# Sharing the write-back of the normalised, modulated activations between the Vector and Scalar engines, with new PSUM banks for layer 1's transposes

A Trainium2 kernel in raw Bass, reviewed for correctness before it was run.

## The reference

~~~python
import math
import jax, jax.numpy as jnp
from jax import lax
import numpy as np
D_MODEL = 1024
BATCH = 1
SEQ = 256
DEPTH = 2
HY_WIDTH = 768
HY_EMB = 33
HY_FFN = 64
HY_FAST_DECAY_PCT = 0.3
HY_SLOW_DECAY_PCT = 1.5
HY_TARGET = 1e-2
HEAD_DIM = 64
ATT_GROUPS = ((128, 1), (512, 4), (2048, 16))
HEADS_PER_GROUP = 4
N_HEADS = HEADS_PER_GROUP * len(ATT_GROUPS)
ATT_WIDTH = N_HEADS * HEAD_DIM
ATT_OUT = HEADS_PER_GROUP * HEAD_DIM
ROPE_THETA = 10000.0
N_BRANCHES = 2
IN_SPLITS = (3 * HY_WIDTH, ATT_WIDTH, ATT_WIDTH, ATT_WIDTH, D_MODEL, D_MODEL)
IN_COLS = sum(IN_SPLITS)
N_EXPERTS = 16
N_GROUPS = 4
EXPERTS_PER_GROUP = N_EXPERTS // N_GROUPS
TOP_K = 2
D_EXPERT = 512
NORM_EPS = 1e-6
MASK_VALUE = -1e30
kernel_name = "hybrid_hyena_dilated_attn_grouped_moe_encoder"
def rms_norm(x, g):
    xf = x.astype(jnp.float32)
    y = xf * lax.rsqrt(jnp.mean(xf * xf, axis=-1, keepdims=True) + NORM_EPS)
    return (y * g.astype(jnp.float32)).astype(x.dtype)
def modulate(h, shift, scale):
    return h * (1 + scale[:, None, :]) + shift[:, None, :]
def short_conv(u, w, b):
    L = u.shape[1]
    up = jnp.pad(u, ((0, 0), (1, 1), (0, 0)))
    return up[:, :L] * w[0] + up[:, 1:L + 1] * w[1] + up[:, 2:] * w[2] + b
def hyena_filters(L, w1, b1, w2, b2, w3, b3, w4, freq):
    f32 = jnp.float32
    t = jnp.linspace(0.0, 1.0, L, dtype=f32)[:, None]
    bands = (HY_EMB - 1) // 2
    w = 2.0 * math.pi * jnp.arange(L, dtype=f32)[:, None] / L
    f = jnp.linspace(1e-4, bands - 1, bands, dtype=f32)[None, :]
    z = jnp.concatenate([t, jnp.cos(f * w), -jnp.sin(f * w)], axis=-1)
    fr = freq.astype(f32)
    h = jnp.sin(fr * (z @ w1.astype(f32) + b1.astype(f32)))
    h = jnp.sin(fr * (h @ w2.astype(f32) + b2.astype(f32)))
    h = jnp.sin(fr * (h @ w3.astype(f32) + b3.astype(f32)))
    k = (h @ w4.astype(f32)).reshape(L, 2, HY_WIDTH)
    max_decay = math.log(HY_TARGET) / HY_FAST_DECAY_PCT
    min_decay = math.log(HY_TARGET) / HY_SLOW_DECAY_PCT
    deltas = jnp.linspace(min_decay, max_decay, HY_WIDTH, dtype=f32)
    decay = jnp.exp(-t * jnp.abs(deltas)[None, :])
    k = k * decay[:, None, :]
    return k[:, 0], k[:, 1]
def bidir_long_conv(z, k_fwd, k_bwd):
    L, C = k_fwd.shape
    kern = jnp.concatenate([k_fwd, jnp.zeros((1, C), jnp.float32), k_bwd[:0:-1]], axis=0)
    kf = jnp.fft.rfft(kern, axis=0)
    zf = jnp.fft.rfft(z.astype(jnp.float32), n=2 * L, axis=1)
    y = jnp.fft.irfft(zf * kf[None], n=2 * L, axis=1)[:, :L]
    return y.astype(z.dtype)
def hyena_mixer(u, w_sc, b_sc, w1, b1, w2, b2, w3, b3, w4, freq, hy_bias):
    L = u.shape[1]
    u = short_conv(u, w_sc, b_sc)
    x0, x1, v = jnp.split(u, 3, axis=-1)
    zv = v * x1
    k_fwd, k_bwd = hyena_filters(L, w1, b1, w2, b2, w3, b3, w4, freq)
    y = bidir_long_conv(zv, k_fwd, k_bwd) + zv * hy_bias
    return y * x0
def rope(x, pos):
    half = HEAD_DIM // 2
    inv = ROPE_THETA ** (-jnp.arange(half, dtype=jnp.float32) / half)
    ang = pos.astype(jnp.float32)[:, None] * inv[None, :]
    cos = jnp.cos(ang)[None, :, None, :]
    sin = jnp.sin(ang)[None, :, None, :]
    xf = x.astype(jnp.float32)
    a, b = xf[..., :half], xf[..., half:]
    return jnp.concatenate([a * cos - b * sin, b * cos + a * sin], axis=-1).astype(x.dtype)
def dilated_band_attention(q, k, v, dil, radius):
    B, L, H, Dh = q.shape
    Ls = L // dil
    nb = -(-Ls // radius)
    Lp = nb * radius
    def strided(t):
        return t.reshape(B, Ls, dil, H, Dh).transpose(0, 2, 3, 1, 4)
    pad4 = ((0, 0), (0, 0), (0, 0))
    qs = jnp.pad(strided(q), pad4 + ((0, Lp - Ls), (0, 0))).reshape(B, dil, H, nb, radius, Dh)
    kp = jnp.pad(strided(k), pad4 + ((radius, Lp - Ls + radius), (0, 0))).reshape(B, dil, H, nb + 2, radius, Dh)
    vp = jnp.pad(strided(v), pad4 + ((radius, Lp - Ls + radius), (0, 0))).reshape(B, dil, H, nb + 2, radius, Dh)
    def band(t):
        return jnp.concatenate([t[:, :, :, 0:nb], t[:, :, :, 1:nb + 1], t[:, :, :, 2:nb + 2]], axis=4)
    kb, vb = band(kp), band(vp)
    s = jnp.einsum('bghnqd,bghnkd->bghnqk', qs, kb, preferred_element_type=jnp.float32) * (Dh ** -0.5)
    blk = jnp.arange(nb)[:, None] * radius
    qpos = blk + jnp.arange(radius)[None, :]
    kpos = blk - radius + jnp.arange(3 * radius)[None, :]
    mask = ((jnp.abs(qpos[:, :, None] - kpos[:, None, :]) <= radius)
            & (kpos[:, None, :] >= 0) & (kpos[:, None, :] < Ls))
    s = jnp.where(mask, s, MASK_VALUE)
    m = jnp.max(s, axis=-1, keepdims=True)
    p = jnp.where(mask, jnp.exp(s - m), 0.0)
    den = jnp.maximum(jnp.sum(p, axis=-1, keepdims=True), 1e-30)
    o = jnp.einsum('bghnqk,bghnkd->bghnqd', (p / den).astype(v.dtype), vb)
    lse = (m + jnp.log(den))[..., 0]
    o = o.reshape(B, dil, H, Lp, Dh)[:, :, :, :Ls].transpose(0, 3, 1, 2, 4).reshape(B, L, H, Dh)
    lse = lse.reshape(B, dil, H, Lp)[:, :, :, :Ls].transpose(0, 3, 1, 2).reshape(B, L, H)
    return o, lse
def dilated_attention_mixer(q, k, v):
    B, L = q.shape[:2]
    outs, lses = [], []
    for g, (win, dil) in enumerate(ATT_GROUPS):
        sl = slice(g * HEADS_PER_GROUP, (g + 1) * HEADS_PER_GROUP)
        o, l = dilated_band_attention(q[:, :, sl], k[:, :, sl], v[:, :, sl], dil, win // (2 * dil))
        outs.append(o)
        lses.append(l)
    alpha = jax.nn.softmax(jnp.stack(lses, axis=0), axis=0)
    o = jnp.sum(alpha[..., None].astype(q.dtype) * jnp.stack(outs, axis=0), axis=0)
    return o.reshape(B, L, ATT_OUT)
def grouped_moe(h, router_w, router_bias, w1, w3, w2):
    B, L, D = h.shape
    t = h.reshape(B * L, D)
    scores = jax.nn.sigmoid(jnp.matmul(t, router_w, preferred_element_type=jnp.float32))
    biased = scores + router_bias.astype(jnp.float32)
    grp = biased.reshape(-1, N_GROUPS, EXPERTS_PER_GROUP)
    grp_score = jnp.sum(lax.top_k(grp, TOP_K)[0], axis=-1)
    sel = jnp.argmax(grp_score, axis=-1)
    in_grp = jnp.arange(N_GROUPS)[None, :] == sel[:, None]
    masked = jnp.where(in_grp[:, :, None], grp, MASK_VALUE).reshape(-1, N_EXPERTS)
    _, idx = lax.top_k(masked, TOP_K)
    wts = jnp.take_along_axis(scores, idx, axis=-1)
    wts = wts / jnp.sum(wts, axis=-1, keepdims=True)
    gates = jnp.sum(jax.nn.one_hot(idx, N_EXPERTS, dtype=jnp.float32) * wts[..., None], axis=1)
    gates = gates.astype(t.dtype)
    y = jnp.zeros_like(t)
    for e in range(N_EXPERTS):
        a = jax.nn.silu(t @ w1[e]) * (t @ w3[e])
        y = y + gates[:, e:e + 1] * (a @ w2[e])
    return y.reshape(B, L, D)
def setup_inputs(seed: int = 0) -> dict:
    key = jax.random.key(seed)
    ks = iter(jax.random.split(key, 32))
    def nrm(shape, scale):
        return jax.random.normal(next(ks), shape, jnp.float32) * scale
    D, E, F = D_MODEL, N_EXPERTS, D_EXPERT
    C3 = 3 * HY_WIDTH
    return {
        "x": nrm((BATCH, SEQ, D), 1.0),
        "c": nrm((BATCH, D), 1.0),
        "norm1_g": 1.0 + nrm((DEPTH, D), 0.02),
        "norm2_g": 1.0 + nrm((DEPTH, D), 0.02),
        "w_ada": nrm((DEPTH, D, 6 * D), D ** -0.5),
        "b_ada": nrm((DEPTH, 6 * D), 0.02),
        "w_in": nrm((DEPTH, D, IN_COLS), D ** -0.5),
        "w_sc": nrm((DEPTH, 3, C3), 3 ** -0.5),
        "b_sc": nrm((DEPTH, C3), 0.02),
        "hf_w1": nrm((DEPTH, HY_EMB, HY_FFN), HY_EMB ** -0.5),
        "hf_b1": nrm((DEPTH, HY_FFN), 0.1),
        "hf_w2": nrm((DEPTH, HY_FFN, HY_FFN), HY_FFN ** -0.5),
        "hf_b2": nrm((DEPTH, HY_FFN), 0.1),
        "hf_w3": nrm((DEPTH, HY_FFN, HY_FFN), HY_FFN ** -0.5),
        "hf_b3": nrm((DEPTH, HY_FFN), 0.1),
        "hf_w4": nrm((DEPTH, HY_FFN, 2 * HY_WIDTH), 0.01),
        "hf_freq": 1.0 + nrm((DEPTH, HY_FFN), 0.01),
        "hy_bias": nrm((DEPTH, HY_WIDTH), 0.5),
        "w_br_h": nrm((DEPTH, HY_WIDTH, D), HY_WIDTH ** -0.5),
        "w_br_a": nrm((DEPTH, ATT_OUT, D), ATT_OUT ** -0.5),
        "w_out": nrm((DEPTH, D, D), D ** -0.5),
        "router_w": nrm((D, E), D ** -0.5),
        "router_bias": nrm((E,), 0.01),
        "moe_w1": nrm((DEPTH, E, D, F), D ** -0.5),
        "moe_w3": nrm((DEPTH, E, D, F), D ** -0.5),
        "moe_w2": nrm((DEPTH, E, F, D), F ** -0.5),
        "final_g": 1.0 + nrm((D,), 0.02),
    }
def reference(x, c, norm1_g, norm2_g, w_ada, b_ada, w_in, w_sc, b_sc,
              hf_w1, hf_b1, hf_w2, hf_b2, hf_w3, hf_b3, hf_w4, hf_freq, hy_bias,
              w_br_h, w_br_a, w_out, router_w, router_bias, moe_w1, moe_w3, moe_w2, final_g):
    B, L, D = x.shape
    pos = jnp.arange(L)
    split_idx = [int(v) for v in np.cumsum(IN_SPLITS)[:-1]]
    c_act = jax.nn.silu(c)
    for i in range(DEPTH):
        mod = c_act @ w_ada[i] + b_ada[i]
        sh1, sc1, g1, sh2, sc2, g2 = jnp.split(mod, 6, axis=-1)
        h = modulate(rms_norm(x, norm1_g[i]), sh1, sc1)
        proj = h @ w_in[i]
        u_hy, q, k, v, gate_hy, gate_at = jnp.split(proj, split_idx, axis=-1)
        y_hy = hyena_mixer(u_hy, w_sc[i], b_sc[i], hf_w1[i], hf_b1[i], hf_w2[i], hf_b2[i],
                           hf_w3[i], hf_b3[i], hf_w4[i], hf_freq[i], hy_bias[i])
        q = rope(q.reshape(B, L, N_HEADS, HEAD_DIM), pos)
        k = rope(k.reshape(B, L, N_HEADS, HEAD_DIM), pos)
        v = v.reshape(B, L, N_HEADS, HEAD_DIM)
        y_at = dilated_attention_mixer(q, k, v)
        merged = (jax.nn.sigmoid(gate_hy) * (y_hy @ w_br_h[i])
                  + jax.nn.sigmoid(gate_at) * (y_at @ w_br_a[i]))
        x = x + g1[:, None, :] * (merged @ w_out[i])
        h = modulate(rms_norm(x, norm2_g[i]), sh2, sc2)
        x = x + g2[:, None, :] * grouped_moe(h, router_w, router_bias, moe_w1[i], moe_w3[i], moe_w2[i])
    return rms_norm(x, final_g)
_drawn_inputs = setup_inputs
def setup_inputs(seed=0):
    import zlib
    import numpy as np
    out = dict(_drawn_inputs(seed))
    spreads = {}
    factors = {'hf_freq': 8.0, 'final_g': 2.796}
    for name, (base, spread) in spreads.items():
        noise = np.random.default_rng([zlib.crc32(name.encode()), seed]).standard_normal(out[name].shape)
        drawn = base * np.exp(spread * noise) if base else spread * noise
        out[name] = __import__('jax').numpy.asarray(drawn.astype(out[name].dtype))
    for name, factor in factors.items():
        out[name] = (out[name] * factor).astype(out[name].dtype)
    return out
~~~

## The kernel before

This version passed the check below.

Parts that the change does not touch are left out, as marked.

~~~python
from collections import deque
from contextlib import ExitStack
import numpy as np
import concourse.bass as bass
from concourse import mybir
F32 = mybir.dt.float32
I32 = mybir.dt.int32
ALU = mybir.AluOpType
ACT = mybir.ActivationFunctionType
AX = mybir.AxisListType
P = 128
D = 1024
SEQ = 256
DEPTH = 2
NT = SEQ // P
ND = D // P
HY = 768
NH_CH = HY // P
NSC = 3 * NH_CH
EMB = 33
FFN = 64
HD = 64
HALF = HD // 2
GROUPS = 3
HPG = 4
HEADS = GROUPS * HPG
GW = HPG * HD
RADIUS = 64
DILATION = (1, 4, 16)
CLASSES = DILATION[1]
CLASS = SEQ // CLASSES
KEYS = SEQ + 2 * CLASS
UNITS = NT * HPG
NE = 16
NG = 4
EPG = NE // NG
TOP_K = 2
FE = 512
NF = FE // P
EPS = 1e-6
NEG = -1e30
FIXED = ((0, NE - 1), (1, NE - 2))
FIRST = FIXED[0]
CAP_FIRST = 64
RANKED = NE - 2 * len(FIXED)
PLAN = (((0, 3), (11, 1)), ((2, 2), (8, 1), (9, 1)), ((1, 3), (10, 1)), ((3, 2), (6, 1), (7, 1)), ((4, 2), (5, 2)))
STEPS = len(FIXED) + len(PLAN)
RANKS = [()] * len(FIXED) + [tuple(r for r, _ in step) for step in PLAN]
TILES = [(0, 0, 1, 1)] * len(FIXED) + [tuple(e for e, (_, n) in enumerate(step) for _ in range(n)) for step in PLAN]
MOE = [(s, m, e) for s in range(STEPS) for m in range(3) for e in range(max(TILES[s]) + 1)]
TURNS = 2
W = 512
HW2 = HY // 2
TAPS = SEQ + 1
FOLD = P + 1
SCALE = HD ** -0.5
N_ADA = 6 * D // W
IN_A = 9
N_EARLY = 4
N_LATE = 10
FILTER_C = 5
TAPS_STEP, SPECTRA_STEP = 3, 5
RING = 6
EXTRA = 2 * RING
TABLE, TAIL, ROWS = EXTRA + 4, EXTRA + 5, EXTRA + 6
LAST = {(0, EXTRA): 3, (0, EXTRA + 1): 3, (0, EXTRA + 2): 1, (0, EXTRA + 3): 1, (1, EXTRA + 2): 3, (1, EXTRA + 3): 3}
C_ID = 0
C_ONE = C_ID + P
C_T = C_ONE + P
C_CT = C_T + 2 * NT
C_ST = C_CT + NT * P
C_IC = C_ST + NT * P
C_NYQ = C_IC + NT * FOLD
C_IS = C_NYQ + FOLD
C_COS = C_IS + NT * FOLD
C_SIN = C_COS + SEQ
C_MASK = C_SIN + 2 * SEQ
C_TRI = C_MASK + NT * KEYS
C_IOTA = C_TRI + P
C_DESC = C_IOTA + P
C_STEP = C_DESC + NE
C_BASE = C_STEP + STEPS
C_CAP = C_BASE + NE
C_RBASE = C_CAP + NE
C_RCAP = C_RBASE + NE
C_UP = C_RCAP + NE
C_TWO = C_UP + EPG * EPG
C_ONCE = C_TWO + EPG
C_FOLD = C_ONCE + EPG
C_ALL = C_FOLD + NE
R_N1 = 0
R_WSC = R_N1 + ND
R_BSC = R_WSC + 3 * NSC
R_HYB = R_BSC + NSC
R_ALL = R_HYB + NH_CH
INV2PI = float(np.float32(1.0 / (2.0 * np.pi)))
MAGIC = 1.5 * 2.0 ** 23
N_MLP = 6
N_REST = 3
N_SMALL = 5 * DEPTH + 2
TWOPI_HI = 6.28125
TWOPI_LO = float(2.0 * np.pi - 6.28125)
PI_SAFE = 3.1415925
def constants():
# ... lines 105 to 125 left out
    tab[:, C_COS:C_COS + SEQ] = np.tile(np.cos(ang), (P // HALF, 1))
    tab[:, C_SIN:C_SIN + SEQ] = -np.tile(np.sin(ang), (P // HALF, 1))
    tab[:, C_SIN + SEQ:C_SIN + 2 * SEQ] = np.tile(np.sin(ang), (P // HALF, 1))
# ... lines 129 to 167 left out
def trunk_kernel(nc, t, out):
    with ExitStack() as ctx:
        def sb(name, shape, dt=F32):
            return ctx.enter_context(nc.sbuf_tensor(name, shape, dt))
        def sem(name):
            return ctx.enter_context(nc.semaphore(name))
# ... lines 174 to 179 left out
        LATE = 2 * 8 * W
# ... lines 181 to 197 left out
        KX = hy[:, 4 * HY:5 * HY]
# ... lines 199 to 233 left out
        AREA = 6656
# ... lines 235 to 270 left out
        cut[0] = 0
        hg = hT[:, :, 0:P]
        sel = region(NT * P).rearrange("p (t s) -> p t s", t=NT)
        selg = [region(NT * P).rearrange("p (t s) -> p t s", t=NT) for _ in range(2)]
# ... lines 275 to 304 left out
        gscore, grank, chosen = [region(NT * NG).rearrange("p (t g) -> p t g", t=NT) for _ in range(3)]
        xT = hT[:, :, :].rearrange("p k n -> p (k n)").rearrange("p (t k s) -> p t k s", t=NT, k=ND)
        def row(i, tt):
            a = rt_at + (i * NT + tt) * NE
            return area[:, a:a + NE + 4]
        fing = g1b
        def hw4(l, b, n):
# ... lines 312 to 314 left out
            if (b, n) == (1, 1):
                return hT[rows, 0:HW2 // P, P:SEQ]
            return ((rates, vec_rows), (attended,))[b][n][rows, 0:HW2]
        bank = [ctx.enter_context(nc.psum_tensor(f"bank{i}", [P, 512], F32)) for i in range(8)]
# ... lines 319 to 357 left out
        a_chain = sem("a_chain")
        p_c = sem("p_c")
        v_c = sem("v_c")
        a_c = sem("a_c")
        p_vec = sem("p_vec")
        p_hv = sem("p_hv")
        v_vec = sem("v_vec")
        v_ada = sem("v_ada")
        p_mod = sem("p_mod")
        v_mod = sem("v_mod")
        v_A1 = sem("v_A1")
        v_A2 = sem("v_A2")
        p_fil = sem("p_fil")
        v_fu = sem("v_fu")
        a_fh = sem("a_fh")
        p_kt = sem("p_kt")
        v_kt = sem("v_kt")
        p_ks = sem("p_ks")
        a_ks = sem("a_ks")
        v_kx = sem("v_kx")
        a_sq = sem("a_sq")
        v_xn = sem("v_xn")
        p_tr = sem("p_tr")
        v_hT = sem("v_hT")
        p_u = sem("p_u")
        a_u = sem("a_u")
        v_u = sem("v_u")
        v_fold = sem("v_fold")
        p_qk = sem("p_qk")
        v_qk = sem("v_qk")
        p_v = sem("p_v")
        a_v = sem("a_v")
        p_s = sem("p_s")
        v_s = sem("v_s")
        a_p = sem("a_p")
        v_p = sem("v_p")
        p_pt = sem("p_pt")
        a_pt = sem("a_pt")
        p_o = sem("p_o")
        a_yat = sem("a_yat")
        p_zt = sem("p_zt")
        a_zt = sem("a_zt")
        p_z = sem("p_z")
        v_z = sem("v_z")
        p_y = sem("p_y")
        v_y = sem("v_y")
        p_gate = sem("p_gate")
        a_gate = sem("a_gate")
        p_br = sem("p_br")
# ... lines 407 to 472 left out
        def place_blocks():
            landings = [0] * len(halves)
            free = [(u, None) for u in range(EXTRA)]
            for key in loads:
                L, kind, b, half = key
                if kind == "moe":
# ... lines 479 to 485 left out
                    u, old = free.pop(0)
                    while (L, u) in LAST and b[0] > LAST[L, u]:
                        u, old = free.pop(0)
                    plan[key] = halves[u], u, landings[u] + 16, [old]
                    free.append((u, key))
                else:
                    at = {u: i for i, (u, _) in enumerate(free)}
                    r = min((r for r in range(RING) if 2 * r in at and 2 * r + 1 in at),
                            key=lambda r: max(at[2 * r], at[2 * r + 1]))
                    olds = [free[at[2 * r + h]][1] for h in range(2)]
# ... lines 496 to 504 left out
        def released(L, kind, b, half):
            if kind == "ada":
                return (p_ada, b + 1) if L == 0 and b < N_EARLY else (v_ada, L * N_ADA + b + 1)
            if kind == "next":
                return v_ada, (L + 1) * N_ADA + b + 1
# ... lines 510 to 525 left out
        def acc(L, n):
            if N_EARLY <= n < N_LATE:
                return acc_main[n % 2]
            return (acc_next if L or n >= N_LATE else acc_start)[n % 2]
        def rate_bank(l, n):
            return filter_bank(l, n) if l else bank[1 + n]
        def spectra_after(L, c):
            u = 2 * (c - FILTER_C)
            return range(u, u + 2) if L == 0 and c >= FILTER_C and u < 8 else ()
        def taps_after(L, c):
            return range(4 + 2 * c, 6 + 2 * c) if L == 0 and c < 2 else ()
        def nyquist_after(L, c):
            return L == 0 and c == FILTER_C + 4
        def taps_in(L, s, spot):
            return range(4 * spot, 4 * spot + 4) if L + 1 < DEPTH and s == TAPS_STEP else ()
        def spectra_in(L, s, spot):
            return range(4 * spot, 4 * spot + 4) if L + 1 < DEPTH and s == SPECTRA_STEP else ()
# ... lines 543 to 554 left out
        def _(sp):
# ... lines 556 to 561 left out
            for L, kind, b, half in loads:
# ... lines 563 to 585 left out
                elif kind == "moe":
                    s, m, e = b
                    if (m, e, half) == (0, 0, 0) and s >= len(FIXED):
                        if s == len(FIXED):
                            sp.wait_ge(v_order, L + 1)
# ... lines 591 to 610 left out
        def _(pool):
# ... lines 612 to 625 left out
            for L in range(DEPTH):
# ... lines 627 to 642 left out
                for j in range(4):
                    half = slice(64 * (j % 2), 64 * (j % 2) + 64)
                    pool.dma_start(modT[half, (3 + j // 2) * ND:(4 + j // 2) * ND],
                                   mod_rows[32 * j:32 * j + 1, :].rearrange("a (p k) -> a p k", k=ND)).then_inc(s_gbias, 16)
                if L + 1 < DEPTH:
# ... lines 648 to 660 left out
        def _(pe):
            def mm(dst, lhsT, rhs, start, stop):
                return pe.matmul(dst, lhsT, rhs, start=start, stop=stop, skip_group_check=True)
            def keep_clock(b, n):
                for _ in range(n):
                    mm(bank[b][:, 0:2 * P], ident, cst[:, C_ID:C_ID + 2 * P], True, True)
            def keep_clock_short(b, n):
                for _ in range(n):
                    mm(bank[b][:, 0:P], ident, ident, True, True)
            for L in range(DEPTH):
# ... lines 671 to 684 left out
                            pe.wait_ge(a_ks, 8)
                        mm(bank[7 if n < N_LATE else 1][:, :], ones, part, True, True).then_inc(p_mod, 1)
                    elif n // 2 in (3, 4):
                        j = 32 * (n - 6)
                        mm(bank[6][j:j + 32, :], ones[:, 0:32], part, True, True).then_inc(p_mod, 1)
                    else:
                        for j in range(4):
                            last = mm(bank[0 if l else 6][:, n * 4 + j:n * 4 + j + 1], part[:, j * P:(j + 1) * P],
                                      ones[:, 0:1], True, True)
                        last.then_inc(p_mod, 1)
                def ada(n):
                    w = block_of("ada", n)
                    if n >= 1:
                        pe.wait_ge(v_ada, n)
                    for h in range(2):
                        for j in range(4):
                            k = h * 4 + j
                            last = mm(bank[4][32 * j:32 * j + 32, :], cpad[:, k, :], w[:, k, :], h == 0, h == 1)
                    last.then_inc(p_ada, 1)
                def transposes_to_h():
                    pe.wait_ge(v_xn, L + 1)
                    pe.wait_ge(a_xn1, L + 1)
                    for k in range(ND):
                        for tt in range(NT):
                            last = pe.transpose(bank[k // 2][:, (k % 2) * SEQ + tt * P:(k % 2) * SEQ + (tt + 1) * P],
                                                xn[:, tt, k * P:(k + 1) * P], ident)
                        if k % 2:
                            last.then_inc(p_tr, 1)
                def rates_to_all(l):
                    if l == 0:
                        pe.wait_ge(s_rates, 16 * 2)
                    for n in range(2):
                        last = mm(rate_bank(l, n)[:, 0:HW2], ones[32 * n:32 * n + 1, :], rates[32 * n:32 * n + 1, :],
                                  True, True)
                    last.then_inc(p_fil, 1)
                def taps(u, l):
                    if u == 0:
                        pe.wait_ge(a_fh, 3)
                        pe.wait_ge(s_taps, (1, 5)[l] * 16)
                        pe.wait_ge(a_dec, 8 * l + (1, 8)[l])
                    b, lt, n = u // (2 * NT), u // 2 % NT, u % 2
                    if u >= 2:
                        pe.wait_ge(v_kt, l * 12 + u - 1)
                    first = (0, FOLD)[lt] if b == 0 else (1, P)[lt]
                    dst = filter_bank(l, n)[:, 0:HW2]
                    if (l, b, n) == (1, 1, 1):
                        dst = dst.rearrange("p (a f) -> p a f", f=P)
                    mm(dst, fh[l * FFN:(l + 1) * FFN, first:first + P], hw4(l, b, n), True, True).then_inc(p_kt, 1)
                def spectrum(u, l):
# ... lines 734 to 741 left out
                if L == 0:
# ... lines 743 to 745 left out
                    mm(bank[7][:, 0:TAPS], hw1[:, :, :].rearrange("k l n -> k (l n)"), zpos[0:EMB, :], True, True)\
                        .then_inc(p_fil, 1)
                    keep_clock(3, 3)
                    pe.wait_ge(s_c, 16)
                    pe.transpose(bank[0][:, 0:ND], crow, ident[0:ND, 0:ND]).then_inc(p_c, 1)
                    pe.wait_ge(s_mlp23, 16 * 2)
                    for s, w in ((1, hw2), (2, hw3)):
# ... lines 753 to 757 left out
                        last.then_inc(p_fil, 1)
                        keep_clock(3, 4)
                    rates_to_all(0)
                    pe.wait_ge(v_c, 2)
# ... lines 762 to 764 left out
                    taps(1, 0)
                    keep_clock_short(3, 7)
                    ada(1)
                    taps(2, 0)
                    taps(3, 0)
                    pe.wait_ge(s_small, 16 * N_SMALL)
                    for l in range(DEPTH):
                        pe.transpose(bank[6][:, l * P:l * P + R_ALL], vrows[l][:, :], ident[0:R_ALL, 0:R_ALL])
                    pe.transpose(bank[6][:, DEPTH * P:DEPTH * P + DEPTH * 6 * ND], brow[:, :],
                                 ident[0:DEPTH * 6 * ND, 0:DEPTH * 6 * ND]).then_inc(p_vec, 1)
                    keep_clock(3, 4)
                    ada(2)
                    pe.wait_ge(v_vec, 4)
                    ada_post(0)
                    ada_post(1)
                    transposes_to_h()
                    ada_post(2)
                    keep_clock(7, 4)
                    ada(3)
                    keep_clock_short(7, 3)
                    ada_post(3)
                    keep_clock(7, 2)
                    keep_clock_short(7, 2)
                else:
                    keep_clock(6, 12)
                    keep_clock_short(6, 2)
                    transposes_to_h()
                for c in range(NSC):
                    w = block_of("in", c // 4)
                    if c >= 4:
                        pe.wait_ge(v_u, L * NSC + c - 3)
                    for k in range(ND):
                        if c == 0 and k % 2 == 0:
                            pe.wait_ge(v_hT, L * 4 + k // 2 + 1)
                        last = mm(bank[c % 4][:, 0:SEQ], w[:, k, (c % 4) * P:(c % 4 + 1) * P], hT[:, k, :],
                                  k == 0, k == ND - 1)
                    last.then_inc(p_u, 1)
                    for u in taps_after(L, c):
                        taps(u, L)
                    for u in spectra_after(L, c):
                        spectrum(u, L)
                    if c in (9, 13, 16):
                        ada_post(4 + (c - 8) // 4)
                def project(g):
                    col = NSC * P + g * GW
                    b, o = col // W, col % W
                    w = block_of("in", b)
                    if g >= 2:
                        pe.wait_ge(v_qk, L * 6 + g - 1)
                    for xx in range(2):
                        for k in range(ND):
                            for hh in range(HPG):
                                a = o + hh * HD + xx * HALF
                                last = mm(bank[4 + g % 2][hh * HALF:(hh + 1) * HALF, xx * SEQ:(xx + 1) * SEQ],
                                          w[:, k, a:a + HALF], hT[:, k, :], k == 0, k == ND - 1)
                    last.then_inc(p_qk, 1)
                def conv_turn():
                    pe.wait_ge(v_kx, (L + 1) * 2)
# ... lines 823 to 873 left out
                def near_values():
                    w = block_of("in", 7)
                    for tt in range(NT):
                        for k in range(ND):
                            last = mm(bank[6][:, tt * GW:(tt + 1) * GW], hT[:, k, tt * P:(tt + 1) * P], w[:, k, GW:W],
                                      k == 0, k == ND - 1)
                    last.then_inc(p_v, 1)
                def class_values(pair):
                    w = block_of("in", 8)
                    for r in range(2 * pair, 2 * pair + 2):
                        for k in range(ND):
                            for g in range(2):
                                last = mm(bank[(7, 4)[pair]][g * CLASS:(g + 1) * CLASS, r % 2 * GW:(r % 2 + 1) * GW],
                                          hT[:, k, :].rearrange("p (j r) -> p r j", r=CLASSES)[:, r, :],
                                          w[:, k, g * GW:(g + 1) * GW], k == 0, k == ND - 1)
                    last.then_inc(p_v, 1)
# ... lines 890 to 925 left out
                def gate(q, tt, half):
                    w = block_of("in", IN_A + q)
                    if q >= 1 and half == 0:
                        pe.wait_ge(a_gate, L * 8 + 2 * q + tt - 1)
                    for k in range(4 * half, 4 * half + 4):
                        last = mm(bank[(7, 4)[tt]][:, :], hT[:, k, tt * P:(tt + 1) * P], w[:, k, :],
                                  k == 0, k == ND - 1)
                    if half:
# ... lines 934 to 985 left out
                if L + 1 < DEPTH:
                    pe.wait_ge(v_A1, L + 2)
                def turn_x(tt):
                    pe.wait_ge(v_wo, L * 4 + NT + tt + 1)
                    columns = x[:, tt, :].rearrange("p (m k) -> p k m", k=ND)
                    for k in range(ND):
                        last = pe.transpose(bank[4 + 2 * tt + k // 4][:, (k % 4) * P:(k % 4 + 1) * P],
                                            columns[:, k, :], ident)
                        if k % 4 == 3:
                            last.then_inc(p_tr, 1)
                def route(tt):
                    for r in range(2):
# ... lines 998 to 1091 left out
                def scatter(s):
# ... lines 1093 to 1095 left out
                    for tt in range(NT):
                        for h in range(2):
                            if tt == 0:
                                pe.wait_ge(v_yS, n * 2 + h + 1)
                            if n:
                                pe.wait_ge(v_acc, (n - 1) * 4 + k + 1)
                            if L + 1 < DEPTH and k == 2 and s + 1 == TAPS_STEP - 1:
                                pe.wait_ge(a_dec, (L + 2) * 8)
                            if L + 1 < DEPTH and k == 2 and s + 1 in (TAPS_STEP, TAPS_STEP + 1):
                                pe.wait_ge(v_kt, (L + 1) * 12 + 4 * (s + 2 - TAPS_STEP))
                            if L + 1 < DEPTH and k == 2 and s + 1 in (SPECTRA_STEP, SPECTRA_STEP + 1):
                                pe.wait_ge(a_ks, (L + 1) * 8 + 4 * (s + 2 - SPECTRA_STEP))
                            k += 1
                            mm(bank[2 + 2 * tt + h][:, :], selT[:, tt * P:(tt + 1) * P],
                               yS[:, h * W:(h + 1) * W], True, True).then_inc(p_sc, 1)
                def next_filter(s, spot):
                    if L + 1 < DEPTH and (s, spot) == (TAPS_STEP - 1, 0):
                        pe.wait_ge(v_acc, (L * STEPS + s - 1) * 4)
                        rates_to_all(L + 1)
                    if taps_in(L, s, spot) or spectra_in(L, s, spot):
                        pe.wait_ge(v_acc, (L * STEPS + s - 1 + spot) * 4)
                    for u in taps_in(L, s, spot):
                        taps(u, L + 1)
                    for u in spectra_in(L, s, spot):
                        spectrum(u, L + 1)
                keep_clock_short(7, 2)
                pe.wait_ge(a_xn, L + 1)
                gather(0)
# ... lines 1124 to 1142 left out
                with pe.If(over > 0):
                    X = spill[L]
# ... lines 1145 to 1187 left out
        def _(sc):
# ... lines 1189 to 1197 left out
            for L in range(DEPTH):
                vT = vTs[L]
                def squares():
                    for tt in range(NT):
                        last = sc.activation(xn[:, tt, :], x[:, tt, :], ACT.Square, scale=D ** -0.5,
                                             accum_out=ss[:, tt:tt + 1])
                    last.then_inc(a_chain, 1)
                    sc.wait_ge(a_chain, L * 4 + 1)
                    sc.activation(rs[:, :], ss[:, :], ACT.Sqrt, bias=eps[:, :]).then_inc(a_sq, 1)
                def spectrum_kept(u, l):
                    b, m, n = u // 4, u // 2 % 2, u % 2
                    sc.wait_ge(p_ks, l * 8 + u + 1)
                    sc.activation((Kr, Ks)[b][:, m, n * HW2:(n + 1) * HW2], filter_bank(l, n)[:, 0:HW2], ACT.Copy)\
                      .then_inc(a_ks, 1)
                def decay(l):
                    sc.wait_ge(p_fil, 4 + l)
                    for b in range(2):
                        for lt in range(NT):
                            for n in range(2):
                                at = C_T + b * NT + lt
                                sc.activation(decays[l][:, b, lt, n * HW2:(n + 1) * HW2], rate_bank(l, n)[:, 0:HW2], ACT.Exp,
                                              scale=cst[:, at:at + 1]).then_inc(a_dec, 1)
                sc.wait_ge(v_layer, L + 1)
                if L == 0:
                    for s in range(3):
                        sc.wait_ge(v_fu, s + 1)
                        sc.activation(fh[:, :], fu, ACT.Sin).then_inc(a_fh, 1)
                    decay(0)
                    sc.wait_ge(s_x, 16 * NT)
                    squares()
                else:
                    sc.wait_ge(v_ss, L)
                    sc.activation(rs[:, :], ss[:, :], ACT.Sqrt, bias=eps[:, :]).then_inc(a_sq, 1)
                sc.wait_ge(v_rs, L + 1)
                sc.activation(xn[:, 1, :], x[:, 1, :], ACT.Copy, scale=rs[:, 1:2]).then_inc(a_xn1, 1)
                for c in range(NSC):
                    sc.wait_ge(p_u, L * NSC + c + 1)
                    if c >= 2 * NH_CH + 1:
                        sc.wait_ge(v_u, L * NSC + c)
                    dst = x0T[:, c, :] if c < NH_CH else zvT[:, c - NH_CH, :] if c < 2 * NH_CH else tmp[:, 0:SEQ]
                    sc.activation(dst, bank[c % 4][:, 0:SEQ], ACT.Identity,
                                  bias=vT[:, R_BSC + c:R_BSC + c + 1],
                                  scale=vT[:, R_WSC + NSC + c:R_WSC + NSC + c + 1]).then_inc(a_u, 1)
                    for u in spectra_after(L, c):
                        spectrum_kept(u, L)
                for tt in range(NT):
                    for half in range(2):
                        sc.wait_ge(p_zt, L * 4 + 2 * tt + half + 1)
                        sc.activation(ztok[:, tt, half * HW2:(half + 1) * HW2],
                                      bank[tt * 2 + half][:, 0:HW2], ACT.Copy).then_inc(a_zt, 1)
                def weigh(tt):
                    sc.wait_ge(v_s, L * NT + tt + 1)
                    for u in range(tt * HPG, (tt + 1) * HPG):
                        last = sc.activation(prob[:, u, :], prob[:, u, :], ACT.Exp, bias=stat[:, 2, u:u + 1],
                                             scale=SCALE, accum_out=stat[:, 1, u:u + 1])
                    last.then_inc(a_p, 1)
                def keep_values(n, dst, src):
                    sc.wait_ge(p_v, L * 3 + n + 1)
                    sc.activation(dst.rearrange("p a n -> p (a n)"), src[:, :], ACT.Copy).then_inc(a_v, 1)
                def open_gate(q, tt):
# ... lines 1258 to 1287 left out
                def square_part(n, tt):
                    sc.wait_ge(v_wo, L * 4 + 2 * n + tt + 1)
                    return sc.activation(merged[:, tt, n * W:(n + 1) * W], x[:, tt, n * W:(n + 1) * W], ACT.Square,
                                         scale=D ** -0.5, accum_out=ssq[:, n, tt:tt + 1])
                def root(tt):
                    sc.wait_ge(a_chain, L * 4 + 3 + tt)
                    return sc.activation(rs[:, tt:tt + 1], ssq[:, 1, tt:tt + 1], ACT.Sqrt, bias=sse[:, tt:tt + 1])
                def keep_xT(tt):
                    sc.wait_ge(p_tr, L * 8 + 4 + 2 * tt + 2)
                    sc.activation(xT[:, tt, 4:ND, :].rearrange("p k s -> p (k s)"), bank[5 + 2 * tt][:, :], ACT.Copy)\
                      .then_inc(a_xT, 1)
# ... lines 1299 to 1314 left out
                for tt in range(NT):
                    last = sc.activation(xn[:, tt, :].rearrange("p (k m) -> p k m", k=ND),
                                         x[:, tt, :].rearrange("p (m k) -> p k m", k=ND), ACT.Copy,
                                         scale=rs[:, tt:tt + 1])
                last.then_inc(a_xn, 1)
                def rows_to_h():
                    for k in range(4):
                        last = sc.activation(hg[:, k, :], bank[2][:, k * P:(k + 1) * P], ACT.Identity,
                                             bias=modT[:, 3 * ND + k:3 * ND + k + 1], scale=A2[:, k:k + 1])
                    return last
                sc.wait_ge(p_hg, L * STEPS * 2 + 1)
                rows_to_h().then_inc(a_hg, 1)
                for s in range(STEPS):
                    n = L * STEPS + s
                    sc.wait_ge(p_up, n * 2 + 1)
                    sc.activation(sil, bank[0][:, :], ACT.Silu).then_inc(a_sil, 1)
                    if L + 1 < DEPTH and s == TAPS_STEP - 1:
                        decay(L + 1)
                    for u in spectra_in(L, s, 0):
# ... lines 1334 to 1347 left out
                with sc.If(over > 0):
                    X = spill[L]
# ... lines 1350 to 1382 left out
                sc.activation(stat[:, 10, 0:1], eps[:, :], ACT.Sqrt)
                used = ((sil, actT[:, :, :].rearrange("p f s -> p (f s)")), (hT[:, 0:4, P:SEQ], hT[:, 4:ND, P:SEQ]))
                for tt in range(NT):
                    for h in range(2):
                        sc.wait_ge(v_acc, ((L + 1) * STEPS - 1) * 4 + 2 * tt + h + 1)
                        last = sc.activation(used[tt][h], x[:, tt, h * W:(h + 1) * W], ACT.Square, scale=D ** -0.5,
                                             accum_out=ssq[:, h, tt:tt + 1])
                last.then_inc(a_chain, 1)
            sc.wait_ge(v_ss, DEPTH)
            sc.activation(rs[:, :], ss[:, :], ACT.Sqrt, bias=eps[:, :]).then_inc(a_sq, 1)
            sc.wait_ge(v_fin, 1)
            sc.wait_ge(v_rs, DEPTH + 1)
            sc.activation(xn[:, 0, 0:W], x[:, 0, 0:W], ACT.Copy, scale=rs[:, 0:1]).then_inc(a_chain, 1)
            for n, (tt, h) in enumerate(((0, 1), (1, 1))):
                sc.wait_ge(v_fin, 2 * n + 2)
# ... lines 1398 to 1400 left out
        def _(dv):
# ... lines 1402 to 1415 left out
            for L in range(DEPTH):
# ... lines 1417 to 1422 left out
                def ada_part(n, k, l=L, kind="ada"):
# ... lines 1424 to 1426 left out
                    if k == 0:
                        dv.wait_ge(landing, value)
                        if n >= 2 or kind == "next":
                            dv.wait_ge(p_mod, l * N_ADA + n - 1)
                        link(dv.tensor_scalar(part, wk, c, None, ALU.mult))
# ... lines 1432 to 1434 left out
                        dv.scalar_tensor_tensor(part, wk, c, part, ALU.mult, ALU.add).then_inc(v_ada, 1)
                def ada_parts(first, start, stop):
                    for i in range(start, stop):
                        ada_part(first + i // ND, i % ND)
                def ada_gate(n):
                    if n // 2 in (2, 5):
                        g = g1b if n // 2 == 2 else g2b
                        cols = slice((n % 2) * W, (n % 2 + 1) * W)
                        dv.wait_ge(s_gbias, L * 96 + 32)
                        dv.wait_ge(p_mod, L * N_ADA + n + 1)
                        dv.tensor_tensor(g[:, cols], bank[7 if n < N_LATE else 1][:, :], g[:, cols], ALU.add).then_inc(v_mod, 1)
                def norm():
                    if L:
                        dv.wait_ge(a_chain, L * 4 + 1)
                        dv.tensor_tensor(ss[:, :], ssq[:, 0, :], ssq[:, 1, :], ALU.add).then_inc(v_ss, 1)
                        dv.wait_ge(v_ss, L)
                    else:
                        dv.wait_ge(a_sq, 1)
                    halved(link)
                    dv.wait_ge(a_sq, L * 2 + 1)
                    rsqrt(link)
                    dv.sem_inc(v_rs, 1)
                    return dv.tensor_scalar(xn[:, 0, :], x[:, 0, :], rs[:, 0:1], None, ALU.mult)
                def to_h():
                    for j in range(4):
                        dv.wait_ge(p_tr, L * 8 + j + 1)
                        for k in (2 * j, 2 * j + 1):
                            last = dv.tensor_scalar(hT[:, k, :], bank[j][:, (k % 2) * SEQ:(k % 2 + 1) * SEQ],
                                                    A1[:, k:k + 1], modT[:, k:k + 1], ALU.mult, ALU.add)
                        last.then_inc(v_hT, 1)
                def angle(s):
                    dv.wait_ge(p_fil, s + 1)
                    if s:
                        dv.wait_ge(a_fh, s)
                    link(dv.tensor_scalar(fu, bank[7][:, 0:TAPS], hvT[:, s:s + 1], hvT[:, 3:4], ALU.add, ALU.mult))
                    link(dv.tensor_scalar(fk, fu, INV2PI, MAGIC, ALU.mult, ALU.add))
                    link(dv.tensor_scalar(fk, fk, MAGIC, None, ALU.subtract))
                    link(dv.scalar_tensor_tensor(fu, fk, -TWOPI_HI, fu, ALU.mult, ALU.add))
                    link(dv.scalar_tensor_tensor(fu, fk, -TWOPI_LO, fu, ALU.mult, ALU.add))
                    dv.tensor_scalar(fu, fu, PI_SAFE, -PI_SAFE, ALU.min, ALU.max).then_inc(v_fu, 1)
                def shift_and_scale(l):
                    dv.wait_ge(p_mod, l * N_ADA + N_EARLY)
                    cols = slice(0, 2 * ND)
                    link(dv.tensor_tensor(modT[:, cols], bank[0 if l else 6][:, cols], bT[:, l, cols], ALU.add))
                    dv.scalar_tensor_tensor(A1[:, :], modT[:, ND:2 * ND], 1.0, vTs[l][:, R_N1:R_N1 + ND],
                                            ALU.add, ALU.mult).then_inc(v_A1, 1)
                    dv.wait_ge(v_A1, l + 1)
                def decayed(u, l):
                    b, lt, n = u // (2 * NT), u // 2 % NT, u % 2
                    dv.wait_ge(a_dec, 8 * l + u + 1)
                    dv.wait_ge(p_kt, l * 8 + u + 1)
                    taps = decays[l][:, b, lt, n * HW2:(n + 1) * HW2]
                    dv.tensor_tensor(taps, filter_bank(l, n)[:, 0:HW2], taps, ALU.mult).then_inc(v_kt, 1)
                def butterfly(l, half):
# ... lines 1489 to 1531 left out
                for c in range(NSC):
# ... lines 1533 to 1550 left out
                    for u in taps_after(L, c):
                        decayed(u, L)
                    if L == 0 and c in (2, 3):
                        butterfly(0, c - 2)
                    if c and nyquist_after(L, c - 1):
                        nyquist_row(L)
                    if c >= 2:
# ... lines 1558 to 1564 left out
                def second_shift_and_scale():
                    dv.wait_ge(s_gbias, L * 96 + 96)
                    cols = slice(3 * ND, 5 * ND)
                    link(dv.tensor_tensor(modT[:, cols], modT[:, cols], b2[:, L, :, :].rearrange("p a k -> p (a k)"),
                                          ALU.add))
                    dv.scalar_tensor_tensor(A2[:, :], modT[:, 4 * ND:5 * ND], 1.0, n2[:, L, :],
                                            ALU.add, ALU.mult).then_inc(v_A2, 1)
                    dv.wait_ge(v_A2, L + 1)
                    link(dv.tensor_tensor(shifted, router[:, :, :],
                                          modT[:, 3 * ND:4 * ND].unsqueeze(2).to_broadcast([P, ND, NE]), ALU.mult))
                    dv.tensor_reduce(shift_sum, shifted.rearrange("p k e -> p e k"), AX.X, ALU.add).then_inc(v_sh, 1)
                def rope(g):
# ... lines 1577 to 1698 left out
                def keep_xT(tt):
                    dv.wait_ge(p_tr, L * 8 + 4 + 2 * tt + 1)
                    dv.tensor_copy(xT[:, tt, 0:4, :].rearrange("p k s -> p (k s)"), bank[4 + 2 * tt][:, :])\
                      .then_inc(v_xT, 1)
# ... lines 1703 to 1865 left out
                with dv.If(over > 0):
                    X = spill[L]
# ... lines 1868 to 1905 left out
            L = DEPTH
# ... lines 1907 to 1919 left out
_INS = ["x", "c", "norm1_g", "norm2_g", "w_ada", "b_ada", "w_in", "w_sc", "b_sc", "hf_w1", "hf_b1", "hf_w2", "hf_b2",
        "hf_w3", "hf_b3", "hf_w4", "hf_freq", "hy_bias", "w_br_h", "w_br_a", "w_out", "router_w", "router_bias",
        "moe_w1", "moe_w3", "moe_w2", "final_g"]
def kernel(**inputs):
# ... lines 1924 to 1927 left out
    for name in _INS:
        a = np.ascontiguousarray(inputs[name])
        arrays[f"in_{name}_dram"] = a
        t[name] = nc.dram_tensor(f"in_{name}_dram", a.shape, mybir.dt.from_np(a.dtype), kind="ExternalInput").ap()
    for name, a in zip(("cst", "decay", "zpos"), constants()):
        arrays[f"in_{name}_dram"] = a
        t[name] = nc.dram_tensor(f"in_{name}_dram", a.shape, F32, kind="ExternalInput").ap()
    out = nc.dram_tensor("out_0_dram", (1, SEQ, D), F32, kind="ExternalOutput").ap()
# ... lines 1936 to 1939 left out
~~~

## The change

The step that moves the transposed, normalised input from PSUM to `hT` while applying shift and scale ran on the Vector engine alone, and the first projection waited for it. Now Vector takes transposed banks 0 and 2 and Scalar takes banks 1 and 3, with one semaphore increment per column block, so the tensor engine can start on each block as it lands. In layer 1 the transposes go to banks 4 to 7, so the first projection into bank 0 need not wait for the write-back to release that bank. The clock-keeping matmuls of layer 1 move to bank 1.

~~~diff
--- before.py
+++ after.py
@@ -378,8 +378,9 @@
         a_sq = sem("a_sq")
         v_xn = sem("v_xn")
         p_tr = sem("p_tr")
         v_hT = sem("v_hT")
+        a_hT = sem("a_hT")
         p_u = sem("p_u")
         a_u = sem("a_u")
         v_u = sem("v_u")
         v_fold = sem("v_fold")
@@ -705,9 +706,9 @@
                     pe.wait_ge(v_xn, L + 1)
                     pe.wait_ge(a_xn1, L + 1)
                     for k in range(ND):
                         for tt in range(NT):
-                            last = pe.transpose(bank[k // 2][:, (k % 2) * SEQ + tt * P:(k % 2) * SEQ + (tt + 1) * P],
+                            last = pe.transpose(bank[4 * L + k // 2][:, (k % 2) * SEQ + tt * P:(k % 2) * SEQ + (tt + 1) * P],
                                                 xn[:, tt, k * P:(k + 1) * P], ident)
                         if k % 2:
                             last.then_inc(p_tr, 1)
                 def rates_to_all(l):
@@ -785,18 +786,19 @@
                     ada_post(3)
                     keep_clock(7, 2)
                     keep_clock_short(7, 2)
                 else:
-                    keep_clock(6, 12)
-                    keep_clock_short(6, 2)
+                    keep_clock(1, 8)
+                    keep_clock_short(1, 3)
                     transposes_to_h()
                 for c in range(NSC):
                     w = block_of("in", c // 4)
                     if c >= 4:
                         pe.wait_ge(v_u, L * NSC + c - 3)
                     for k in range(ND):
-                        if c == 0 and k % 2 == 0:
-                            pe.wait_ge(v_hT, L * 4 + k // 2 + 1)
+                        if c == 0:
+                            turned_on = L * 4 + k // 4 * 2 + k % 2 + 1
+                            pe.wait_ge((v_hT, a_hT)[k // 2 % 2], turned_on if L or k else 2)
                         last = mm(bank[c % 4][:, 0:SEQ], w[:, k, (c % 4) * P:(c % 4 + 1) * P], hT[:, k, :],
                                   k == 0, k == ND - 1)
                     last.then_inc(p_u, 1)
                     for u in taps_after(L, c):
@@ -1229,8 +1231,14 @@
                     sc.wait_ge(v_ss, L)
                     sc.activation(rs[:, :], ss[:, :], ACT.Sqrt, bias=eps[:, :]).then_inc(a_sq, 1)
                 sc.wait_ge(v_rs, L + 1)
                 sc.activation(xn[:, 1, :], x[:, 1, :], ACT.Copy, scale=rs[:, 1:2]).then_inc(a_xn1, 1)
+                sc.wait_ge(v_A1, L + 1)
+                for j in (1, 3):
+                    sc.wait_ge(p_tr, L * 8 + j + 1)
+                    for k in (2 * j, 2 * j + 1):
+                        sc.activation(hT[:, k, :], bank[4 * L + j][:, (k % 2) * SEQ:(k % 2 + 1) * SEQ], ACT.Identity,
+                                      bias=modT[:, k:k + 1], scale=A1[:, k:k + 1]).then_inc(a_hT, 1)
                 for c in range(NSC):
                     sc.wait_ge(p_u, L * NSC + c + 1)
                     if c >= 2 * NH_CH + 1:
                         sc.wait_ge(v_u, L * NSC + c)
@@ -1455,14 +1463,13 @@
                     rsqrt(link)
                     dv.sem_inc(v_rs, 1)
                     return dv.tensor_scalar(xn[:, 0, :], x[:, 0, :], rs[:, 0:1], None, ALU.mult)
                 def to_h():
-                    for j in range(4):
+                    for j in (0, 2):
                         dv.wait_ge(p_tr, L * 8 + j + 1)
                         for k in (2 * j, 2 * j + 1):
-                            last = dv.tensor_scalar(hT[:, k, :], bank[j][:, (k % 2) * SEQ:(k % 2 + 1) * SEQ],
-                                                    A1[:, k:k + 1], modT[:, k:k + 1], ALU.mult, ALU.add)
-                        last.then_inc(v_hT, 1)
+                            dv.tensor_scalar(hT[:, k, :], bank[4 * L + j][:, (k % 2) * SEQ:(k % 2 + 1) * SEQ],
+                                             A1[:, k:k + 1], modT[:, k:k + 1], ALU.mult, ALU.add).then_inc(v_hT, 1)
                 def angle(s):
                     dv.wait_ge(p_fil, s + 1)
                     if s:
                         dv.wait_ge(a_fh, s)
~~~

## The check

The check is the build for the chip, then a run in the instruction-level simulator with its race detector on. The run must end, and the outputs must be finite and agree with the reference within bounds. The ways it can end:

A. it passes
B. a data race: two accesses to the same memory (SBUF, PSUM or DRAM) that nothing orders, a PSUM bank conflict among them
C. a semaphore race: a wait that different increments can meet, or an increment or clear that is not ordered with a wait and can change what the wait sees
D. deadlock or hang: instructions wait on each other for ever, whether the build finds the cycle, the simulator stops, or the run times out
E. NaN or inf turns up in an output or on the way
F. wrong values: finite, but they differ from the reference by more than the check allows
G. a read of memory that was never written or still holds another tile's data, or an access out of bounds
H. the build refuses the kernel: no space, an operand or instruction that the hardware rules do not allow, or a check of the builder such as low-precision accumulation
I. the chip stops the program with an error

## The review, before the run

**Counts of `v_hT` and `a_hT`.** Vector now increments once per k for k = 0, 1, 4, 5. Scalar does so for k = 2, 3, 6, 7. That is four each per layer, so the base `L * 4` holds.

The wait is `L * 4 + k // 4 * 2 + k % 2 + 1` on `(v_hT, a_hT)[k // 2 % 2]`. For k = 0..7 this gives v1, v2, a1, a2, v3, v4, a3, a4, which matches the order of increments. Each semaphore has one writing engine.

**Bank 0 in layer 0.** The transposes stay in banks 0 to 3, and projection c = 0 writes bank 0 while Vector reads k = 0 and k = 1 from it. The code waits for 2 there (`turned_on if L or k else 2`). By the end of c = 0, PE has waited for `v_hT` 4 and `a_hT` 4, so c = 1..3 may write banks 1 to 3.

**Banks 4 to 7 in layer 1.**
- Banks 4 and 5 are layer 0's scatter banks (`bank[2 + 2 * tt + h]`). Vector's last accumulation leads through `v_acc`, Scalar's squares, `a_chain` and Vector's norm to `v_xn`, which PE awaits before transposing.
- The old `keep_clock(6, 12)` already wrote bank 6 at this point. Bank 7's last MoE reader is not visible. It most likely precedes the `v_yS` wait in the last scatter, and Vector's `v_xn` comes later still.
- Later writers of banks 4 to 7 (`project`, `near_values`, `class_values`, `ada_post(4)` at c = 9) follow c = 0 on PE, hence both sets of reads.

**Bank 1 under `keep_clock(1, 8)`.** This has no wait of its own. Silu reads bank 0, so the other up projection presumably uses bank 1. Its reader must finish before the down projection, and PE waits for `v_yS` before the last scatter. The late gate rows in bank 1 are consumed before the MoE. The spill block is hidden but should have the same dependence. The Trainium skill's "PSUM — Partial Sum Buffer" page says engines collide per bank and quadrant, so this mattered.

**Scalar operands.** Scalar awaits `v_A1 >= L + 1`. `shift_and_scale` runs once per layer and links the `modT` write before the `A1` write, so both are visible. Layer 1's values overwrite `A1` and `modT` during layer 0. That Vector code waits for `p_mod` 16, which PE raises after its `a_hT` waits, so the write-after-read is ordered.

**`hT` reuse at layer 1.** Scalar's junk squares write `hT[:, 0:4, P:SEQ]` and `hT[:, 4:ND, P:SEQ]`. They finish before `a_chain`, then `v_ss`, then Scalar's new writes. PE's reads of `hg` precede its transposes, which Scalar awaits through `p_tr`. In layer 0, `v_A1` covers the early ada partial sums, since it follows `p_mod` 4.

**`p_tr`.** There are eight increments per layer. Scalar waits for `L * 8 + 2` and `L * 8 + 4`, Vector for `L * 8 + 1` and `L * 8 + 3`. All are reachable.

**Deadlock.** Scalar blocks on `v_A1` after issuing `a_xn1`. PE's remaining work before the c loop (`ada_post(2)`, `ada(3)`, `ada_post(3)`) and `shift_and_scale(0)` need nothing further from Scalar in the code shown. Its next job needed `p_u` anyway.

**Numerics and legality.** Identity with column bias and scale from PSUM is already used in `rows_to_h`. The result is scale times input plus bias, as before, in fp32. Shapes match: 256 columns per k.

**Least trust.** Vector no longer awaits the fourth transposed bank. If hidden Vector work before its first `a_u` wait writes memory aliased to `xn[:, :, 768:1024]`, for instance through `acc_main`, it would race. A hidden wait that reads `v_hT` at 4 as "all of `hT` is done" would also be wrong. Nothing visible does either. One extra semaphore should fit.

Chances: A 0.82, B 0.09, C 0.02, D 0.02, E 0.01, F 0.02, G 0.01, H 0.01, I 0.00.

Forecast: A

## The result

The version passed the check. It also gave the right result on a Trainium2 chip.

## An earlier try

An earlier version of this change failed with a data race:

~~~text
PsumBankConflict: PSUM bank conflict (core 0): DVE READ(bank0) and the earlier Activation READ(bank0) both use PSUM bank 0, partitions 0-31, and nothing orders them: the earlier instruction is Activation instruction #24 and engine DVE is only synchronized with Activation instructions through #23. Two engines may not access one 2048-byte PSUM bank within the same 32-partition quadrant at the same time, reads included and whether or not their bytes overlap (here partitions 0-127 on Activation and 0-127 on DVE): the bank is one single-ported RAM per partition and the hardware does not arbitrate. On trn2 the NEFF runs to completion and NRT reports TRAINIUM_NC_ERROR_TYPE_PSUM_COLLISION (NRT_EXEC_COMPLETED_WITH_ERR, code 1004), a colliding read can return corrupted data and a colliding Activation or DVE write is mostly dropped; measured for every pairing of a PE write, an Activation read or write and a DVE read or write in one block, clean across quadrants and across banks. Order the two with a semaphore wait, or put them on different banks. (neuron-cc's scheduler fences such pairs, in a pass concourse does not run; Tile serializes the accesses to each PSUM bank.)
[cut]
~~~

From that version to this one:

~~~diff
--- before.py
+++ after.py
@@ -701,19 +701,19 @@
                         for j in range(4):
                             k = h * 4 + j
                             last = mm(bank[4][32 * j:32 * j + 32, :], cpad[:, k, :], w[:, k, :], h == 0, h == 1)
                     last.then_inc(p_ada, 1)
                 def transposes_to_h():
                     pe.wait_ge(v_xn, L + 1)
                     pe.wait_ge(a_xn1, L + 1)
                     for k in range(ND):
                         for tt in range(NT):
-                            last = pe.transpose(bank[k // 2][:, (k % 2) * SEQ + tt * P:(k % 2) * SEQ + (tt + 1) * P],
+                            last = pe.transpose(bank[4 * L + k // 2][:, (k % 2) * SEQ + tt * P:(k % 2) * SEQ + (tt + 1) * P],
                                                 xn[:, tt, k * P:(k + 1) * P], ident)
                         if k % 2:
                             last.then_inc(p_tr, 1)
                 def rates_to_all(l):
                     if l == 0:
                         pe.wait_ge(s_rates, 16 * 2)
                     for n in range(2):
                         last = mm(rate_bank(l, n)[:, 0:HW2], ones[32 * n:32 * n + 1, :], rates[32 * n:32 * n + 1, :],
                                   True, True)
@@ -781,28 +781,29 @@
                     transposes_to_h()
                     ada_post(2)
                     keep_clock(7, 4)
                     ada(3)
                     keep_clock_short(7, 3)
                     ada_post(3)
                     keep_clock(7, 2)
                     keep_clock_short(7, 2)
                 else:
-                    keep_clock(6, 8)
-                    keep_clock_short(6, 3)
+                    keep_clock(1, 8)
+                    keep_clock_short(1, 3)
                     transposes_to_h()
                 for c in range(NSC):
                     w = block_of("in", c // 4)
                     if c >= 4:
                         pe.wait_ge(v_u, L * NSC + c - 3)
                     for k in range(ND):
                         if c == 0:
-                            pe.wait_ge((v_hT, a_hT)[k % 2], L * 4 + k // 2 + 1)
+                            turned_on = L * 4 + k // 4 * 2 + k % 2 + 1
+                            pe.wait_ge((v_hT, a_hT)[k // 2 % 2], turned_on if L or k else 2)
                         last = mm(bank[c % 4][:, 0:SEQ], w[:, k, (c % 4) * P:(c % 4 + 1) * P], hT[:, k, :],
                                   k == 0, k == ND - 1)
                     last.then_inc(p_u, 1)
                     for u in taps_after(L, c):
                         taps(u, L)
                     for u in spectra_after(L, c):
                         spectrum(u, L)
                     if c in (9, 13, 16):
                         ada_post(4 + (c - 8) // 4)
@@ -1226,23 +1227,23 @@
                     decay(0)
                     sc.wait_ge(s_x, 16 * NT)
                     squares()
                 else:
                     sc.wait_ge(v_ss, L)
                     sc.activation(rs[:, :], ss[:, :], ACT.Sqrt, bias=eps[:, :]).then_inc(a_sq, 1)
                 sc.wait_ge(v_rs, L + 1)
                 sc.activation(xn[:, 1, :], x[:, 1, :], ACT.Copy, scale=rs[:, 1:2]).then_inc(a_xn1, 1)
                 sc.wait_ge(v_A1, L + 1)
-                for j in range(4):
+                for j in (1, 3):
                     sc.wait_ge(p_tr, L * 8 + j + 1)
-                    k = 2 * j + 1
-                    sc.activation(hT[:, k, :], bank[j][:, SEQ:2 * SEQ], ACT.Identity, bias=modT[:, k:k + 1],
-                                  scale=A1[:, k:k + 1]).then_inc(a_hT, 1)
+                    for k in (2 * j, 2 * j + 1):
+                        sc.activation(hT[:, k, :], bank[4 * L + j][:, (k % 2) * SEQ:(k % 2 + 1) * SEQ], ACT.Identity,
+                                      bias=modT[:, k:k + 1], scale=A1[:, k:k + 1]).then_inc(a_hT, 1)
                 for c in range(NSC):
                     sc.wait_ge(p_u, L * NSC + c + 1)
                     if c >= 2 * NH_CH + 1:
                         sc.wait_ge(v_u, L * NSC + c)
                     dst = x0T[:, c, :] if c < NH_CH else zvT[:, c - NH_CH, :] if c < 2 * NH_CH else tmp[:, 0:SEQ]
                     sc.activation(dst, bank[c % 4][:, 0:SEQ], ACT.Identity,
                                   bias=vT[:, R_BSC + c:R_BSC + c + 1],
                                   scale=vT[:, R_WSC + NSC + c:R_WSC + NSC + c + 1]).then_inc(a_u, 1)
                     for u in spectra_after(L, c):
@@ -1457,22 +1458,23 @@
                         dv.wait_ge(v_ss, L)
                     else:
                         dv.wait_ge(a_sq, 1)
                     halved(link)
                     dv.wait_ge(a_sq, L * 2 + 1)
                     rsqrt(link)
                     dv.sem_inc(v_rs, 1)
                     return dv.tensor_scalar(xn[:, 0, :], x[:, 0, :], rs[:, 0:1], None, ALU.mult)
                 def to_h():
-                    for j in range(4):
+                    for j in (0, 2):
                         dv.wait_ge(p_tr, L * 8 + j + 1)
-                        dv.tensor_scalar(hT[:, 2 * j, :], bank[j][:, 0:SEQ], A1[:, 2 * j:2 * j + 1],
-                                         modT[:, 2 * j:2 * j + 1], ALU.mult, ALU.add).then_inc(v_hT, 1)
+                        for k in (2 * j, 2 * j + 1):
+                            dv.tensor_scalar(hT[:, k, :], bank[4 * L + j][:, (k % 2) * SEQ:(k % 2 + 1) * SEQ],
+                                             A1[:, k:k + 1], modT[:, k:k + 1], ALU.mult, ALU.add).then_inc(v_hT, 1)
                 def angle(s):
                     dv.wait_ge(p_fil, s + 1)
                     if s:
                         dv.wait_ge(a_fh, s)
                     link(dv.tensor_scalar(fu, bank[7][:, 0:TAPS], hvT[:, s:s + 1], hvT[:, 3:4], ALU.add, ALU.mult))
                     link(dv.tensor_scalar(fk, fu, INV2PI, MAGIC, ALU.mult, ALU.add))
                     link(dv.tensor_scalar(fk, fk, MAGIC, None, ALU.subtract))
                     link(dv.scalar_tensor_tensor(fu, fk, -TWOPI_HI, fu, ALU.mult, ALU.add))
                     link(dv.scalar_tensor_tensor(fu, fk, -TWOPI_LO, fu, ALU.mult, ALU.add))
~~~

## Which parts matter

Each of these was run through the same check:

- the change without its part at lines 797 to 798 (from `if c == 0 and k % 2 == 0:`) of the kernel before: failed with a data race ("PsumBankConflict: PSUM bank conflict (core 0): PE WRITE(bank0) and the earlier DVE READ(bank0) both use PSUM bank 0, partitions 0-31, and nothing orders them: the earlier instruction is DVE instruction #43 and engine PE is only synchronized with DVE instructions through #42. Two engines may not access one 2048-byte PSUM bank within the same 32-partition quadrant at the same time, reads included and whether or not their bytes overlap (here partitions 0-127 on DVE and 0-127 on PE): the bank is one single-ported RAM per partition and the hardware does not a")
- the change without its part at lines 1233 to 1233 (from `for c in range(NSC):`) of the kernel before: deadlocked ("DeadlockException: Deadlock detected! / simulate(): machine quiescent with 54 timeline(s) still parked — deadlock: /   core 0 I-1027: parked on SemWait { wait: SyncWait { sync_type: semaphore, id: 190, ant_name: Some("v_sh"), wait_mode: sem_ge_imm, wait_value: Some(1), wait_reg: None }, receive_overhead_ns: 8 }")
- the change without its part at lines 1459 to 1464 (from `for j in range(4):`) of the kernel before: failed with a data race ("PsumBankConflict: PSUM bank conflict (core 0): DVE READ(bank1) and the earlier Activation READ(bank1) both use PSUM bank 1, partitions 0-31, and nothing orders them: the earlier instruction is Activation instruction #25 and engine DVE is only synchronized with Activation instructions through #23. Two engines may not access one 2048-byte PSUM bank within the same 32-partition quadrant at the same time, reads included and whether or not their bytes overlap (here partitions 0-127 on Activation and 0-127 on DVE): the bank is one single-ported RAM per partiti")

## Why

**Each transposed bank has one evacuating engine.** Vector loops `for j in (0, 2):` and Scalar loops `for j in (1, 3):`, and both read `bank[4 * L + j]`. In layer 0 Vector reads banks 0 and 2 and Scalar banks 1 and 3; in layer 1 the pairs are 4, 6 and 5, 7. No bank is shared, so these reads need no order between the two engines.

The earlier try split by column block instead. Vector took columns `0:SEQ` and Scalar `SEQ:2 * SEQ` of the same `bank[j]`, both released by the same `p_tr` value. It failed with "DVE READ(bank0) and the earlier Activation READ(bank0)". Disjoint bytes did not help: the message says "reads included and whether or not their bytes overlap". The run with the old Vector loop put back shows the same rule on bank 1, because Vector then read all four banks while Scalar still read banks 1 and 3.

**The first projection overwrites a transposed bank in layer 0.** For c = 0, PE writes `bank[c % 4]`, which is bank 0. Vector reads bank 0 twice, for k = 0 and k = 1, and now increments `v_hT` after each. The line `turned_on if L or k else 2` makes PE wait for both. With the old wait put back, k = 0 waits for `v_hT` 1, which Vector reaches after its first read. That run failed with "PE WRITE(bank0) and the earlier DVE READ(bank0)". The old wait also never consults `a_hT`, so Scalar's blocks of `hT` would have been read unordered; the tool stopped at the bank conflict.

Banks 1 to 3 are written by c = 1 to 3. By the end of c = 0, PE has waited for `v_hT` 4 and `a_hT` 4, so all eight reads are done.

**Counts.** Each engine increments four times per layer, and the waits for k = 0..7 in layer 0 are v2, v2, a1, a2, v3, v4, a3, a4. In layer 1 they are v5, v6, a5, a6, v7, v8, a7, a8.

With Scalar's new block left out, the run deadlocked. In code order, PE's c = 0, k = 2 wait for `a_hT` 1 stands before its `last.then_inc(p_u, 1)`. Scalar, without the block, goes on to `sc.wait_ge(p_u, L * NSC + c + 1)`. PE waits for an increment that no instruction makes, and Scalar then waits for PE. The printed parked wait is on `v_sh`, one of 54 timelines; that it lies downstream of this stall is inferred, since the instruction that waits on `v_sh` is in lines left out.

**Scalar's operands.** Scalar now reads `A1` and `modT`, which Vector writes. `sc.wait_ge(v_A1, L + 1)` orders this, since `v_A1` is raised by the `A1` instruction that follows the linked `modT` write. Layer 1's rewrite waits for `p_mod` 1 * 12 + 4 = 16. PE reaches that count after its `a_hT` waits of layer 0, so Scalar's reads are over. Dropping the `v_A1` wait was not run.

**Layer 1 banks.** The transposes and both readers use `4 * L`, so they agree. With the first projection in bank 0 and the transposes in banks 4 to 7, k = 0 may start after `v_hT` 5.

**Not settled.** Restoring only the transpose's old bank, or only `keep_clock(6, 12)`, was not run. The last users of banks 1 and 7 before layer 1 are partly in lines left out; the passing run reported no conflict there. Whether the change is faster is not shown.

## On a chip

For values nothing is left open on these inputs, because the version also gave the right result on a Trainium2 chip. That run alone would not prove the bank ordering: the Trainium skill's page "PSUM — Partial Sum Buffer" ties a collision to two accesses at the same time, and a pair that nothing orders may happen not to overlap in one run, so the ordering rests on the race detector and the code. Nothing shown gives a time on the chip.

## The review in hindsight

The forecast was right. The decisive step was that projection c = 0 writes bank 0 while Vector reads k = 0 and k = 1 from it: "The code waits for 2 there". The run with the old wait put back failed on exactly that pair of accesses, a PE write and a Vector read of bank 0. The table of waits and increments was also right, and the run without Scalar's block showed that those waits depend on Scalar's increments.

There is one real gap. The review never states the property on which the earlier try failed, that Vector and Scalar must not read one bank at the same time. It lists "k = 0, 1, 4, 5" and "k = 2, 3, 6, 7" only to count increments, and it brings in the bank-and-quadrant rule only for the clock-keeping matmuls.

The check was available in the printed lines: `4 * L + k // 2` is the transposed bank, so in layer 0 the two lists are banks 0, 2 and banks 1, 3. A split by `k % 2` would have given the same tidy count of four each and still raced. The "Least trust" paragraph pointed to hidden aliasing and a hidden `v_hT` reader; no run showed either to matter.

## What to carry to other kernels

When the evacuation of PSUM is shared between Vector and Scalar, split it by whole bank: two reads of disjoint columns in one bank and 32-partition quadrant still conflict if nothing orders them. When a semaphore's increments become finer, recheck every wait that used a count to mean "this bank is free", because the old number may now be reached after only part of the bank has been read. When a second engine takes over part of the work, confirm that its increments stand before any wait of its own that depends on the consumer.
